# A change to a kernel

A Trainium2 kernel in raw Bass. Each change is traced through the code before it is run; then its result is given, and at the end why.

## The inputs

From the reference program:

~~~python
D_MODEL = 1024
BATCH = 1
SEQ = 512
DEPTH = 2
DEC_BATCH = 1
DEC_SEQ = 32
PAST_LEN = 512
CHUNK = 64
BAND_CHUNKS = 8
WINDOW_A = BAND_CHUNKS * CHUNK
HA = 8
DHA = 64
HB = 4
DHB = 64
HC = 4
DHC = 128
N_MEM = 256
REL_CLIP = 128
D_FF = 2816
QBLOCK = 128
D_MIX = HA * DHA + HB * 2 * DHB
D_IN = 3 * HA * DHA + 3 * HB * 2 * DHB
EPS = 1e-6
NEG_INF = -1e30
kernel_name = 'streaming_hybrid_band_diff_encoder'
_drawn_inputs = setup_inputs
def setup_inputs(seed: int = 0) -> dict:
    key = jax.random.key(seed)
    ks = jax.random.split(key, 21)
    def nrm(k, shape, scale):
        return jax.random.normal(k, shape, jnp.float32) * scale
    wa = min(WINDOW_A, PAST_LEN)
    return {
        'x_prompt': nrm(ks[0], (BATCH, SEQ, D_MODEL), 1.0),
        'x_sample': nrm(ks[1], (DEC_BATCH, DEC_SEQ, D_MODEL), 1.0),
        'mem_prompt': nrm(ks[2], (BATCH, N_MEM, D_MODEL), 1.0),
        'cache_a_k': nrm(ks[3], (DEPTH, DEC_BATCH, wa, HA, DHA), 1.0),
        'cache_a_v': nrm(ks[4], (DEPTH, DEC_BATCH, wa, HA, DHA), 1.0),
        'cache_b_k': nrm(ks[5], (DEPTH, DEC_BATCH, PAST_LEN, HB, 2, DHB), 1.0),
        'cache_b_v': nrm(ks[6], (DEPTH, DEC_BATCH, PAST_LEN, HB, 2 * DHB), 1.0),
        'cache_mem_k': nrm(ks[7], (DEPTH, DEC_BATCH, N_MEM, HC, DHC), 1.0),
        'cache_mem_v': nrm(ks[8], (DEPTH, DEC_BATCH, N_MEM, HC, DHC), 1.0),
        'norm_g': 1.0 + nrm(ks[9], (DEPTH, 8, D_MODEL), 0.05),
        'w_ffn_gu': nrm(ks[10], (DEPTH, 2, D_MODEL, 2 * D_FF), D_MODEL ** -0.5),
        'w_ffn_dn': nrm(ks[11], (DEPTH, 2, D_FF, D_MODEL), D_FF ** -0.5),
        'w_in': nrm(ks[12], (DEPTH, D_MODEL, D_IN), D_MODEL ** -0.5),
        'rel_bias': nrm(ks[13], (DEPTH, HA, 2 * REL_CLIP + 1), 0.1),
        'diff_lambda': nrm(ks[14], (DEPTH, 4, DHB), 0.1),
        'subln_g': 1.0 + nrm(ks[15], (DEPTH, 2 * DHB), 0.05),
        'w_out': nrm(ks[16], (DEPTH, D_MIX, D_MODEL), D_MIX ** -0.5),
        'mem_norm_g': 1.0 + nrm(ks[17], (DEPTH, D_MODEL), 0.05),
        'w_cq': nrm(ks[18], (DEPTH, D_MODEL, HC * DHC), D_MODEL ** -0.5),
        'w_ckv': nrm(ks[19], (DEPTH, D_MODEL, 2 * HC * DHC), D_MODEL ** -0.5),
        'w_co': nrm(ks[20], (DEPTH, HC * DHC, D_MODEL), (HC * DHC) ** -0.5),
    }
def setup_inputs(seed=0):
    import zlib
    import numpy as np
    out = dict(_drawn_inputs(seed))
    spreads = {}
    factors = {'rel_bias': 5.054}
    for name, (base, spread) in spreads.items():
        noise = np.random.default_rng([zlib.crc32(name.encode()), seed]).standard_normal(out[name].shape)
        drawn = base * np.exp(spread * noise) if base else spread * noise
        out[name] = __import__('jax').numpy.asarray(drawn.astype(out[name].dtype))
    for name, factor in factors.items():
        out[name] = (out[name] * factor).astype(out[name].dtype)
    return out
~~~

## The kernel

This version passes the check below. Parts that the changes do not touch are left out, as marked.

~~~python
import math
import numpy as np
import concourse.bass as bass
import concourse.mybir as mybir
F32 = mybir.dt.float32
F32R = mybir.dt.float32r
ACT = mybir.ActivationFunctionType
ALU = mybir.AluOpType
AX = mybir.AxisListType
DEPTH, D, DFF = 2, 1024, 2816
SEQ, SAMPLE, NMEM, PAST = 512, 32, 256, 512
T = SEQ + SAMPLE
H = T // 2
KD = D // 128
# ... lines 15 to 21 left out
GU, DN, IN, OUT, CKV, CQ, CO = 22, 8, 12, 4, 4, 2, 2
AT_IN = GU + DN
AT_OUT = AT_IN + IN
# ... lines 25 to 27 left out
AT_FFN = [0, AT_CO + CO]
PAIRS = AT_FFN[1] + GU + DN
# ... lines 30 to 44 left out
def half_of(half):
    return slice(0, T) if half is None else slice(half * H, half * H + H)
def rows_of(i):
    return 128 if i < NT else SAMPLE
def keys_of(unit):
    if unit["kind"] == "C":
        return NMEM
    return 128 * (unit["i"] + 1) if unit["i"] < NT else PAST + SAMPLE
LAG = 3
VALUE_LAG = 5
BANKS = 4
PLACES = {"A": 6, "B": 10, "C": 6}
ORDER = (0, 3, 1, 2, 4)
def schedule():
    n = {"slot": 0, "use": 0, "score": 0, "unit": 0, "biased": 0, "expd": 0, "turned": 0, "split": 0,
         "cache": 0, "combined": 0, "padded": 0}
    uses_all = []
    in_bank = [None] * BANKS
    padded = ([], [])
    probs_owner = {}
    n_probs = {"A": 0, "B": 0, "C": 0}
    def use(kind, wide=1, **more):
        if wide == 2 and n["slot"] % BANKS == BANKS - 1:
            n["slot"] += 1
        first = n["slot"] % BANKS
        held = [in_bank[first + w] for w in range(wide)]
        it = {"use": kind, "bank": first, "use_no": n["use"], **more}
        it["frees"] = [h for i, h in enumerate(held) if h is not None and h not in held[:i]]
        for w in range(wide):
            in_bank[first + w] = it
# ... lines 75 to 78 left out
    def run(units, caches, outs_after):
        turn_at = [t + LAG for t in range(len(units))]
        value_at = [t + VALUE_LAG for t in range(len(units))]
        steps = []
        for t in range(value_at[-1] + 2):
            uses = []
            for kind, tile in caches.get(t, []):
                uses.append(use("cache", of_kind=kind, tile=tile, cache=n["cache"]))
                n["cache"] += 1
            if t < len(units):
                u = units[t]
                u["unit"] = n["unit"]
                n["unit"] += 1
                u["scores"] = []
                for m in range(2 if u["kind"] == "B" else 1):
                    s = use("score", wide=2 if u["i"] == NT and u["kind"] != "C" else 1,
                            of=u, map=m, score=n["score"], expd=n["expd"], unit_here=t)
# ... lines 96 to 98 left out
                    n_probs[u["kind"]] += 1
                    s["before"] = probs_owner.get(s["place"])
                    probs_owner[s["place"]] = u
                    if u["kind"] != "C":
                        s["biased"] = n["biased"]
                        n["biased"] += 1
                    if u["kind"] == "A":
                        side = u["h"] % 2
                        s["pad"] = (side, len(padded[side]) % 2)
                        s["pad_free"] = padded[side][-2] if len(padded[side]) >= 2 else None
                        padded[side].append(s["use_no"])
                        s["padded"] = n["padded"]
                        n["padded"] += 1
                    u["scores"].append(s)
                    uses.append(s)
                if u["kind"] == "B":
                    u["combined"] = n["combined"]
                    n["combined"] += 1
                u["turn_copies"] = 2 if u["i"] == NT and u["kind"] != "C" else 1
                u["turned"] = n["turned"] + u["turn_copies"]
                n["turned"] += u["turn_copies"]
            for last, tiles in outs_after.items():
                if value_at[last] + 1 == t:
                    for tile in tiles:
                        uses.append(use("out", wide=2, tile=tile, split=n["split"]))
                        n["split"] += 1
            steps.append({
                "uses": uses,
                "turn": [u for at_, u in zip(turn_at, units) if at_ == t],
# ... lines 128 to 140 left out
OWN, CROSS, TOTAL, OWN_COUNT, USES, UNITS = schedule()
def build(nc, x_prompt, x_sample, mem_prompt, cache_a_k, cache_a_v, cache_b_k, cache_b_v,
# ... lines 143 to 158 left out
    kcb_t = place("kcb_t", [128, 4, PAST], offset=u_hi_at + 4 * T * 4)
    probs_more = place("probs_more", [128, 4, T], offset=u_lo_at + 4 * T * 4)
    y_ffn = place("y_ffn", [128, KD, T], offset=u_lo_at)
# ... lines 162 to 187 left out
    mapscale = place("mapscale", [128, 4])
# ... lines 189 to 193 left out
    q_pad = place("q_pad", [128, 2, 2, 128])
# ... lines 195 to 202 left out
    qk = place("qk", [128, 16, T])
# ... lines 204 to 208 left out
    kc_t = place("kc_t", [128, 4, PAST])
# ... lines 210 to 219 left out
    y_mix = place("y_mix", [128, KD, T], offset=arena)
# ... lines 221 to 255 left out
    w_hi_ready, w_lo_ready, chunk_done = sem("w_hi_ready"), sem("w_lo_ready"), sem("chunk_done")
# ... lines 257 to 261 left out
    x_turned, x_ready = sem("x_turned"), sem("x_ready")
# ... lines 263 to 268 left out
    y_normed = sem("y_normed")
# ... lines 270 to 278 left out
    slot_ready, biased, expd, combined = sem("slot_ready"), sem("biased"), sem("expd"), sem("combined")
    split_hi, split_lo, cache_kept = sem("split_hi"), sem("split_lo"), sem("cache_kept")
    negated, inverted = sem("negated"), sem("inverted")
    mapscaled = sem("mapscaled")
    turned, turned_kept, values_done, o_kept = sem("turned"), sem("turned_kept"), sem("values_done"), sem("o_kept")
# ... lines 284 to 291 left out
    q_padded = sem("q_padded")
# ... lines 293 to 302 left out
    def bank_ap(bank, rows, n, start=0):
        return flat[0:rows, bank * 512 + start:bank * 512 + start + n]
    def slot_ap(slot, rows, n, start=0):
# ... lines 306 to 315 left out
    def bank_free(it, l):
        if it["use"] == "cache":
            return cache_kept, l * TOTAL["cache"] + it["cache"] + 1
        if it["use"] == "out":
            return split_lo, l * TOTAL["split"] + it["split"] + 1
        if it["of"]["kind"] == "C":
            return expd, l * TOTAL["expd"] + it["expd"] + 1
        return biased, l * TOTAL["biased"] + it["biased"] + 1
# ... lines 324 to 329 stand in the diff
            return probs[:, place_, :]
        return square[:, place_ - 4, :] if place_ < 6 else probs_more[:, place_ - 6, :]
    def turned_home(u):
        n_ = u["unit"] % 4
        return probs_t[:, n_, :] if n_ < 2 else (sumsq, sumx)[n_ - 2][:, :]
    def settled(engine):
        engine.sem_inc(passed)
# ... lines 337 to 341 left out
    def _(sp):
        def load(pair, slot, src, first=False, n=8):
            if not first:
                sp.wait_ge(w_hi_ready, 2 * pair + slot - 1)
                sp.wait_ge(w_lo_ready, 2 * pair + slot - 1)
# ... lines 347 to 364 left out
        def tiles(base, w, pairs, start=0):
# ... lines 366 to 369 left out
        def load_cache_keys(l, g, k):
            index = g * 4 + k
            if index >= 2:
                sp.wait_ge(slot_ready, l * TOTAL["use"] + cache_use[index - 2] + 1)
            sp.dma_start(kc_nat[:, k % 2, :], k_cache[g][l][bass.ds(k * 128, 128), :]
                           ).then_inc(kc_loaded[k % 2], 16)
        def load_table(l, h):
            if h >= 2:
                sp.wait_ge(biased, l * TOTAL["biased"] + (h - 1) * (NT + 1))
# ... lines 379 to 382 left out
        for l in range(DEPTH):
# ... lines 384 to 387 left out
            sp.wait_ge(chunk_done, (l * PAIRS + AT_IN) * 2)
# ... lines 389 to 407 left out
            sp.wait_ge(values_done, l * TOTAL["unit"] + 8 * (NT + 1))
            sp.dma_start(vc[:, :, :], v_cache[1][l].rearrange("(k p) n -> p k n", p=128)).then_inc(vc_loaded, 16)
            sp.wait_ge(values_done, l * TOTAL["unit"] + 12 * (NT + 1))
# ... lines 411 to 426 left out
    def _(pool):
# ... lines 428 to 442 left out
        pool.memset(q_pad[:, :, :, :], 0.0).then_inc(consts, 1)
# ... lines 444 to 454 left out
        def store_keys(l, g, prompt, sample):
            pool.wait_ge(nat_kept, l * 32 + g * 16 + 8)
            settled(pool)
            pool.dma_start(prompt[l].rearrange("(i p) n -> p i n", p=128), k_nat[:, 0:NT, :]).then_inc(k_stored, 16)
            settled(pool)
            pool.dma_start(sample[l], k_nat[0:SAMPLE, NT, :]).then_inc(k_stored, 16)
        def store_values(l, g, prompt, sample):
            pool.wait_ge(nat_kept, l * 32 + g * 16 + 16)
            settled(pool)
            pool.dma_start(prompt[l].rearrange("(i p) n -> p i n", p=128),
                           v_nat[:, 0:NT, g * 512:(g + 1) * 512]).then_inc(v_stored, 16)
            settled(pool)
            pool.dma_start(sample[l], v_nat[0:SAMPLE, NT, g * 512:(g + 1) * 512]).then_inc(v_stored, 16)
        def pad_query(l, it):
            u, (side, place_) = it["of"], it["pad"]
            part = slice(64 * side, 64 * side + 64)
            tile = u["h"] // 2
            rows = rows_of(u["i"])
            if it["pad_free"] is not None:
                pool.wait_ge(slot_ready, l * TOTAL["use"] + it["pad_free"] + 1)
# ... lines 475 to 480 stand in the diff
            store_keys(l, 0, *k_outs[0])
            store_values(l, 0, *v_outs[0])
            store_keys(l, 1, *k_outs[1])
            pool.wait_ge(qk_kept, l * 16 + 16)
            settled(pool)
            for it in USES:
                if "pad" in it:
# ... lines 488 to 493 stand in the diff
            pool.wait_ge(kv_nat, l * 8 + 8)
            settled(pool)
            pool.dma_start(fl(p_mem_v)[l].rearrange("(k p) n -> p k n", p=128), mv_nat[:, :, :]).then_inc(mem_stored, 16)
            pool.wait_ge(mem_stored, l * 32 + 32)
        pool.wait_ge(k_stored, 64 * DEPTH)
        pool.wait_ge(v_stored, 64 * DEPTH)
        pool.wait_ge(mem_stored, 32 * DEPTH)
    @block.tensor
    def _(pe):
        def turn(out, src):
            rows = src.shape[0]
            return pe.transpose(out, src, ident[0:rows, 0:rows])
        def chunk(pair, slot, bank, inputs, blocks, first, last, count=None):
            pe.wait_ge(w_lo_ready, 2 * pair + slot + 1)
            for b, k in enumerate(blocks):
                if count:
                    count(k)
                product(slot, b, bank, inputs(k), first and b == 0, last and b == len(blocks) - 1)
            return pe_last[0]
        pe_last = [None]
        def product(slot, b, bank, xs, start, stop, half=None):
            hi, lo = xs
            wh = w_hi[:, slot, b * 128:(b + 1) * 128]
            wl = w_lo[:, slot, b * 128:(b + 1) * 128]
            n = hi.shape[-1]
            halves = [(0, H), (H, T)] if n == T else [(0, n)]
            for w, xx, s0, s1 in ((wh, hi, start, False), (wh, lo, False, False), (wl, hi, False, stop)):
                for part, (c0, c1) in enumerate(halves):
                    if half in (None, part):
                        pe_last[0] = pe.matmul(psum[:, bank + part, 0:c1 - c0], w, xx[:, c0:c1], start=s0, stop=s1)
        def half_chunk(pair, slot, bank, inputs, blocks, half, first, last, before=None):
            pe.wait_ge(w_lo_ready, 2 * pair + slot + 1)
# ... lines 526 to 555 left out
        def first_chunks(pair, q, norm_late=None, spread_late=None):
            def sweep(slot, bank, half, weight, part, first=False, last=False):
                for k in range(KD):
                    u = (u_hi, u_lo)[part]
                    pe.wait_ge((u_hi_ready, u_lo_ready)[part], 16 * q + 8 * half + k + 1)
# ... lines 561 to 567 left out
            pe.wait_ge(w_lo_ready, 2 * pair + 1)
# ... lines 569 to 573 left out
            pe.wait_ge(w_lo_ready, 2 * pair + 2)
# ... lines 575 to 580 left out
            sweep(0, 0, 1, w_hi, 1, last=True).then_inc(chunk_done, 1)
            sweep(1, 2, 1, w_lo, 0)
            sweep(1, 2, 1, w_hi, 1, last=True).then_inc(chunk_done, 1)
        def u_in(k):
            return u_hi[:, k, :], u_lo[:, k, :]
        def h_in(k):
            return h_hi[:, k, :], h_lo[:, k, :]
        def ffn(l, f):
# ... lines 589 to 592 left out
            def tile(pair, bank, local):
                for s in range(2):
                    pe.wait_ge((gate_scaled, up_scaled)[s], n * KF + local - 1)
                    chunk(pair, s, bank + 2 * s, u_in, range(KD), True, True).then_inc(chunk_done, 1)
            late_norms(base, q)
            chunk(base + 1, 0, 4, u_in, range(KD), True, True).then_inc(chunk_done, 1)
# ... lines 599 to 606 left out
            half_chunk(base + 1, 1, 6, u_in, range(KD), 1, True, True).then_inc(chunk_done, 1)
# ... lines 608 to 626 left out
            half_chunk(pair, 0, 2, h_in, range(DNB), 1, True, False, early).then_inc(chunk_done, 1)
            half_chunk(pair, 1, 2, h_in, range(DNB, KF), 1, False, True).then_inc(chunk_done, 1)
# ... lines 629 to 634 left out
        def down(l, st, n, pair, parity, m):
            if not (isinstance(m, int) and m < 2):
                pe.wait_ge(y_ready, l * Y_AT[4] + Y_AT[st] + m - 1)
# ... lines 638 to 643 stand in the diff
                    bank = it["bank"]
                    for held in it["frees"]:
                        pe.wait_ge(*bank_free(held, l))
                    if it["use"] == "cache":
# ... lines 648 to 651 left out
                        else:
                            pe.wait_ge(kc_loaded[tile % 2], l * 64 + 32 * (it["of_kind"] == "B") + 16 * (tile // 2 + 1))
                            src = kc_nat[:, tile % 2, :]
# ... lines 655 to 660 stand in the diff
                            pe.wait_ge(o_kept, l * TOTAL["unit"] + 2 * (NT + 1) * (it["tile"] + 1))
                        else:
                            pe.wait_ge(o_kept, l * TOTAL["unit"] + OWN_COUNT["unit"] + (NT + 1) * (it["tile"] + 1))
                        for i in range(NT + 1):
                            mm = turn(bank_ap(bank, 128, rows_of(i), i * 128),
                                      o_nat[0:rows_of(i), it["tile"] % 4, i, :])
# ... lines 667 to 669 left out
                for u in step["turn"]:
                    ub, rows = u["unit"] % 2, rows_of(u["i"])
                    if u["kind"] == "B":
                        pe.wait_ge(combined, l * TOTAL["combined"] + u["combined"] + 1)
                    else:
                        pe.wait_ge(expd, l * TOTAL["expd"] + u["scores"][0]["expd"] + 1)
                    if u["unit"] == 0:
                        pe.wait_ge(nat_kept, l * 32 + 32)
                    if u["unit"] >= 2:
                        pe.wait_ge(turned_kept, l * TOTAL["turned"] + UNITS[u["unit"] - 2]["turned"])
# ... lines 680 to 685 left out
                    mm.then_inc(turned, 1)
                for u in step["value"]:
                    ub, rows, h = u["unit"] % 2, rows_of(u["i"]), u["h"]
                    pe.wait_ge(turned_kept, l * TOTAL["turned"] + u["turned"])
                    if u["unit"] >= 2:
                        pe.wait_ge(o_kept, l * TOTAL["unit"] + u["unit"] - 1)
                    n = keys_of(u)
                    if u["i"] == NT:
                        if u["kind"] == "C":
                            pe.wait_ge(cmv_loaded, l * 16 + 16)
                        else:
                            pe.wait_ge(vc_loaded, l * 32 + (16 if u["kind"] == "A" else 32))
                    tiles = (n + 127) // 128
                    tile = h // 2 if u["kind"] == "A" else h
                    for k in range(tiles):
                        keys = min(128, n - k * 128)
                        at_ = tile * 128 + (512 if u["kind"] == "B" else 0)
# ... lines 703 to 712 left out
        def score(l, it, bank):
            u = it["of"]
            h, i = u["h"], u["i"]
            rows, frames = rows_of(i), slice(i * 128, i * 128 + rows_of(i))
            if u["kind"] == "C":
                if i == NT:
                    pe.wait_ge(cache_kept, l * TOTAL["cache"] + TOTAL["cache"])
                keys = (mk_t if i < NT else cmk_t)[:, h, :]
                return pe.matmul(bank_ap(bank, rows, NMEM), qc[:, h, frames], keys, start=True, stop=True)
            tile, base, cached = (h // 2, 0, 4) if u["kind"] == "A" else (h, 8, 8)
            if u["kind"] == "A":
                pe.wait_ge(q_padded, l * TOTAL["padded"] + it["padded"] + 1)
                part = slice(0, 128)
                q = q_pad[:, it["pad"][0], it["pad"][1], 0:rows]
            else:
                part = slice(64 * it["map"], 64 * it["map"] + 64)
                q = qk[part, base + tile, frames]
            k = qk[part, base + 4 + tile, :]
            if i < NT:
                return pe.matmul(bank_ap(bank, rows, keys_of(u)), q, k[:, 0:keys_of(u)], start=True, stop=True)
            pe.wait_ge(cache_kept, l * TOTAL["cache"] + cached)
            pe.matmul(bank_ap(bank, rows, PAST), q, (kc_t if u["kind"] == "A" else kcb_t)[part, tile, :], start=True, stop=True)
            return pe.matmul(bank_ap(bank, rows, SAMPLE, PAST), q, k[:, SEQ:T], start=True, stop=True)
        pe.wait_ge(iden, 2)
        pe.wait_ge(consts, 4)
        pe.wait_ge(setup_loaded, 80)
        for k in range(KD):
            turn(psum[:, 4, k * 18:(k + 1) * 18], gains_nat[:, k * 128:(k + 1) * 128])
        turn(psum[:, 4, KD * 18:KD * 18 + 2], sub_nat[:, :]).then_inc(setup_t, 1)
        pe.wait_ge(x_loaded, 32)
        for k in range(KD):
            if k >= 2:
                pe.wait_ge(x_ready, k - 1)
            for i in range(NT + 1):
                mm = turn(slot_ap(k % 2, 128, rows_of(i), i * 128),
                          x_nat[0:rows_of(i), i, k * 128:(k + 1) * 128])
            mm.then_inc(x_turned, 1)
        pe.wait_ge(x_ready, KD)
        pe.wait_ge(setup_vals, 5)
        for l in range(DEPTH):
            base = l * PAIRS
            ffn(l, 0)
            def turn_fresh(g, m):
                index = g * 8 + m - 4
                pe.wait_ge(fresh_ready, l * 24 + g * 12 + m + 1)
                par = m % 2
# ... lines 759 to 771 left out
            for g in range(2):
                for m in range(12):
# ... lines 774 to 777 left out
                    elif g or m >= 2:
                        chunk(base + AT_IN + g * 6 + m // 2, m % 2, in_bank(g, m), u_in, range(KD), True, True,
                              norms if (g, m) == (0, 2) else None).then_inc(chunk_done, 1)
# ... lines 781 to 783 left out
                        turn_fresh(g, m - 1)
                turn_fresh(g, 11)
            pe.wait_ge(fresh_ready, l * 24 + 24)
            pe.wait_ge(qk_kept, l * 16 + 16)
# ... lines 788 to 794 stand in the diff
                    for k in range(4 * (m - 5), 4 * (m - 4)):
                        if k >= 4:
                            pe.wait_ge(m_lo_ready, l * 8 + k - 3)
# ... lines 798 to 804 stand in the diff
                    pe.wait_ge(m_lo_ready, l * 8 + 8)
                    norm_y(l, 1, 0)
                    norm_y(l, 1, 1)
            pe.wait_ge(y_ready, y_count(l, 1, 7))
            for m in range(KD + 1):
                if m < KD:
                    if m >= 2:
                        pe.wait_ge(kv_kept, l * 8 + m - 1)
                    chunk(base + AT_CKV + m // 2, m % 2, m % 2, lambda k: (m_hi[:, k, :], m_lo[:, k, :]), range(KD),
                          True, True, count=memory_norms if m == 0 else None).then_inc(chunk_done, 1)
# ... lines 815 to 830 left out
            for m in range(2, 4):
# ... lines 832 to 835 left out
                chunk(base + AT_CQ + 1, m % 2, CQ_BANK[m], u_in, range(KD), True, True).then_inc(chunk_done, 1)
            pe.wait_ge(qc_ready, l * 4 + 4)
            attention(l, CROSS)
            pe.wait_ge(split_lo, (l + 1) * TOTAL["split"])
            def cross_out(m, bank, half=None):
                j, t = divmod(m, 2)
                pe.wait_ge(w_lo_ready, 2 * (base + AT_CO) + j + 1)
                for k in range(4):
                    product(j % 2, 2 * k + t, bank, u_in(k), k == 0, k == 3, half)
                if t and half != 0:
                    pe_last[0].then_inc(chunk_done, 1)
                else:
                    pe_last[0].then_inc(cross_tile, 1)
# ... lines 849 to 865 left out
        for i in range(NT + 1):
            pe.wait_ge(x_ready, 32 * DEPTH + (4 if i < 2 else 8))
# ... lines 868 to 873 left out
    def _(act):
        def copy(out, src, scale=1.0):
            return act.activation(out, src, ACT.Copy, scale=scale)
        def cut_hi(pair, slot, first=False, n=8):
            act.wait_ge(w_loaded[slot], 16 * (pair + 1))
            if not first:
                act.wait_ge(chunk_done, 2 * pair + slot - 1)
            copy(w_blocks(w_hi, slot, n), w_blocks(w_raw, slot, n)).then_inc(w_hi_ready, 1)
        def keep_y(y, l, st, p, post, bank):
            m, half = PIECES[st][p]
            cols = half_of(half)
            if m >= 2:
                before = (m - 2, half) if (m - 2, half) in PIECES[st] else (m - 2, None)
                act.wait_ge(y_summed, s_count(l, st, piece_of(st, *before)))
            if half is None:
                src, sq, dst = banks(bank), two(square[:, m % 2, :]), two(y[:, m, :])
            else:
                src, sq, dst = psum[:, bank + half, 0:H], square[:, m % 2, cols], y[:, m, cols]
            act.activation(sq, src, ACT.Square).then_inc(y_squared, 1)
            act.activation(dst, src, ACT.Copy, scale=gains[:, m, post:post + 1]).then_inc(y_ready, 1)
# ... lines 894 to 903 left out
        def high(q, half, k, gain):
            act.wait_ge(x_ready, 8 * q + (4 * half + k // 2 + 1 if q else k + 1))
            cols = half_of(half)
            act.activation(u_hi[:, k, cols], x[:, k, cols], ACT.Copy, scale=gains[:, k, gain:gain + 1]).then_inc(u_hi_ready, 1)
        def square_x(q, half, p):
            act.wait_ge(x_ready, 8 * q + (4 * half + p + 1 if q else 2 * p + 2))
            cols = half_of(half)
# ... lines 911 to 976 left out
        def attention(l, steps):
            for step in steps:
# ... lines 979 to 989 left out
                for it in step["uses"]:
# ... lines 991 to 995 left out
                    if u["kind"] == "C":
                        act.wait_ge(negated, l * 20 + it["unit_here"] + 1)
                        if it["before"]:
                            act.wait_ge(turned, l * TOTAL["unit"] + it["before"]["unit"] + 1)
                        act.activation(p, bank_ap(it["bank"], rows, n), ACT.Exp, bias=negmax[0:rows, s % 16:s % 16 + 1],
                                       accum_out=rowsum[0:rows, s % 16:s % 16 + 1]).then_inc(expd, 1)
                    else:
                        act.wait_ge(biased, l * TOTAL["biased"] + it["biased"] + 1)
# ... lines 1004 to 1015 left out
        def head_square(l, u):
            i, h, rows = u["i"], u["h"], rows_of(u["i"])
            act.wait_ge(o_kept, l * TOTAL["unit"] + u["unit"] + 1)
            if u["combined"]:
                act.wait_ge(head_sq, l * 20 + u["combined"])
            act.activation(headsquare[0:rows, :], o_nat[0:rows, h, i, :], ACT.Square,
                           accum_out=headsq[0:rows, h * (NT + 1) + i:h * (NT + 1) + i + 1]).then_inc(head_sq, 1)
        def out_high(l, it):
            tile = it["tile"]
            act.wait_ge(slot_ready, l * TOTAL["use"] + it["use_no"] + 1)
            copy(u_hi[:, tile, :], bank_ap(it["bank"], 128, T), scale=sub_gain[:, :] if tile >= 4 else 1.0).then_inc(split_hi, 1)
        def scale_table(l, h):
            act.wait_ge(biased, l * TOTAL["biased"] + (7 * 5 if h == 0 else 40 + 10 * (h - 1)))
# ... lines 1029 to 1039 left out
        for half in range(2):
# ... lines 1041 to 1046 left out
        for l in range(DEPTH):
# ... lines 1048 to 1050 left out
            for g in range(2):
                for m in range(12):
# ... lines 1053 to 1058 left out
                    if m < 8:
                        act.wait_ge(fresh_ready, l * 24 + g * 12 + m + 1)
                        copy(qk[:, g * 8 + m, :], fresh[:, m % 2, :], scale=0.125 if m < 4 else 1.0).then_inc(qk_kept, 1)
# ... lines 1062 to 1067 left out
            for m in range(KD):
# ... lines 1069 to 1075 left out
                    act.activation(memroot[:, :], memsq[:, :], ACT.Sqrt, bias=eps[:, :], scale=1.0 / D).then_inc(mem_root, 1)
                if m in (5, 6):
                    for k in range(4 * (m - 5), 4 * (m - 4)):
# ... lines 1079 to 1085 stand in the diff
            for m in range(KD):
                half, p = divmod(m, 4)
                cut_hi(base + AT_CKV + m // 2 + 1, m % 2)
# ... lines 1089 to 1102 left out
            def keep_cross(p):
                m, half = CO_PIECES[p]
                if half is None or half == 1:
                    if m % 2:
                        act.wait_ge(chunk_done, 2 * crossed + m // 2 + 1)
# ... lines 1108 to 1128 left out
        for i in range(NT + 1):
            act.wait_ge(y_kept, i + 1)
            dst = y_prompt[0, i * 128:(i + 1) * 128, :] if i < NT else y_sample[0]
            act.dma_start(dst, y_nat[0:rows_of(i), i % 2, :]).then_inc(y_stored[i % 2], 16)
# ... lines 1133 to 1135 left out
    def _(dve):
        def stt(out, a, scalar, b, op0, op1):
            return dve.scalar_tensor_tensor(out=out, in0=a, scalar=scalar, in1=b, op0=op0, op1=op1)
        def cut_lo(pair, slot, n=8):
            dve.wait_ge(w_hi_ready, 2 * pair + slot + 1)
            dve.tensor_tensor(w_blocks(w_lo, slot, n), w_blocks(w_raw, slot, n),
                              w_blocks(w_hi, slot, n).bitcast(F32), ALU.subtract).then_inc(w_lo_ready, 1)
        def add_y(l, st, p):
# ... lines 1144 to 1146 left out
            cols = half_of(half)
# ... lines 1148 to 1150 left out
            dve.tensor_tensor(sumsq[:, cols], square[:, 0, cols] if m == 1 else sumsq[:, cols], square[:, m % 2, cols],
                              ALU.add).then_inc(y_summed, 1)
# ... lines 1153 to 1155 left out
        def low(q, half, k, gain):
            cols = half_of(half)
            dve.wait_ge(u_hi_ready, 16 * q + 8 * half + k + 1)
            stt(u_lo[:, k, cols], x[:, k, cols], gains[:, k, gain:gain + 1], u_hi[:, k, cols].bitcast(F32),
                ALU.mult, ALU.subtract).then_inc(u_lo_ready, 1)
        def update_half(l, st, y, half, gain, between=None, later=None):
            q = 4 * l + st + 1
            cols = half_of(half)
            r = psum[:, R_BANK + half, 0:H].rearrange("p (o n) -> p o n", o=1).broadcast_to([128, 2, H])
            dve.wait_ge(y_spread, 8 * l + 2 * st + half + 1)
            for p in range(4):
                part = y[:, 2 * p:2 * p + 2, cols]
                dve.tensor_tensor(part, part, r, ALU.mult).then_inc(y_normed, 1)
                dve.wait_ge(y_normed, 8 * (q - 1) + 4 * half + p + 1)
                into = x[:, 2 * p:2 * p + 2, cols]
                dve.tensor_tensor(into, part, into, ALU.add).then_inc(x_ready, 1)
                if between:
                    between(p)
            if gain is not None:
                dve.wait_ge(x_ready, 8 * q + 4 * half + 4)
                for k in range(KD):
                    low(q, half, k, gain)
                    if later:
                        later(k)
        def fold_x(q, half):
            cols = half_of(half)
            s = SQ[q % 4]
            dve.wait_ge(x_squared, 8 * q + 4 * half + 4)
            dve.tensor_tensor(s[:, 0:4, cols], s[:, 0:4, cols], s[:, 4:8, cols], ALU.add).then_inc(x_summed, 1)
        def sum_x(q, half):
            cols = half_of(half)
# ... lines 1187 to 1189 left out
            dve.tensor_tensor(s[:, 0:2, cols], s[:, 0:2, cols], s[:, 2:4, cols], ALU.add).then_inc(x_summed, 1)
            dve.wait_ge(x_summed, n + 2)
            dve.tensor_tensor(sumx[:, cols], s[:, 0, cols], s[:, 1, cols], ALU.add).then_inc(x_summed, 1)
# ... lines 1193 to 1202 left out
        def ffn(l, f, gain):
# ... lines 1204 to 1206 left out
            def tile(pair, parity, local, n_next=8, first=False):
                dve.wait_ge(chunk_done, 2 * pair + 1)
# ... lines 1209 to 1211 left out
                dve.tensor_tensor(two(gate[:, parity, :]), banks(4 * parity), two(r_pre[:, :]), ALU.mult).then_inc(gate_scaled, 1)
                if not first:
                    cut_lo(pair + 1, 0, n_next)
                dve.wait_ge(chunk_done, 2 * pair + 2)
                dve.tensor_tensor(two(up[:, parity, :]), banks(4 * parity + 2), two(r_pre[:, :]), ALU.mult).then_inc(up_scaled, 1)
                dve.wait_ge(gate_silu, n * KF + local + 1)
                dve.wait_ge(up_scaled, n * KF + local + 1)
                dve.tensor_tensor(up[:, parity, :], up[:, parity, :], gate[:, parity, :], ALU.mult).then_inc(hidden, 1)
# ... lines 1220 to 1251 left out
            update_half(l, st, y_ffn, 0, gain if more else None, between, later)
            update_half(l, st, y_ffn, 1, gain if more else None)
            if more:
                late_sums(q + 1, after)
        def attention(l, steps):
            for t, step in enumerate(steps):
                for it in step["uses"]:
                    if it["use"] == "score":
                        bias(l, it)
                    elif it["use"] == "cache":
                        keys = {"A": kc_t, "B": kcb_t, "C": cmk_t}[it["of_kind"]]
# ... lines 1263 to 1271 stand in the diff
                    if it["use"] == "out" and it["tile"] < 4:
                        out_low(l, it)
        def out_low(l, it):
            tile = it["tile"]
            src = bank_ap(it["bank"], 128, T)
            dve.wait_ge(split_hi, l * TOTAL["split"] + it["split"] + 1)
            high = u_hi[:, tile, :].bitcast(F32)
            if tile >= 4:
                stt(u_lo[:, tile, :], src, sub_gain[:, :], high, ALU.mult, ALU.subtract).then_inc(split_lo, 1)
            else:
                dve.tensor_tensor(u_lo[:, tile, :], src, high, ALU.subtract).then_inc(split_lo, 1)
        def bias(l, it):
            u, s = it["of"], it["score"]
            rows, n = rows_of(u["i"]), keys_of(u)
            col = slice(s % 16, s % 16 + 1)
            dve.wait_ge(slot_ready, l * TOTAL["use"] + it["use_no"] + 1)
            if u["kind"] == "C":
                dve.reduce_max(negmax[0:rows, col], bank_ap(it["bank"], rows, n), AX.X, negate=True).then_inc(negated, 1)
                return
            if u["kind"] == "A":
# ... lines 1292 to 1296 left out
            if it["before"]:
                dve.wait_ge(turned, l * TOTAL["unit"] + it["before"]["unit"] + 1)
            settled(dve)
            start = PAST - 128 * u["i"]
# ... lines 1301 to 1320 stand in the diff
                dve.wait_ge(k_stored, l * 64 + 32)
            dve.wait_ge(fresh_turned, l * 16 + index + 1)
            into = k_nat[:, :, (m - 4) * 128:(m - 3) * 128] if m < 8 else \
                v_nat[:, :, g * 512 + (m - 8) * 128:g * 512 + (m - 7) * 128]
            src = flat[:, 2048 + par * 1024:2048 + par * 1024 + 640].rearrange("p (i n) -> p i n", n=128)
            dve.tensor_copy(into[:, 0:NT, :], src[:, 0:NT, :]).then_inc(nat_kept, 1)
            dve.tensor_copy(into[0:SAMPLE, NT, :], src[0:SAMPLE, NT, :]).then_inc(nat_kept, 1)
        def keep_values(l, u):
            i, h, s = u["i"], u["h"], u["scores"][0]["score"]
            rows = rows_of(i)
            col = slice(s % 16, s % 16 + 1)
            dve.wait_ge(values_done, l * TOTAL["unit"] + u["unit"] + 1)
            if u["kind"] != "B":
                dve.reciprocal(rowinv[0:rows, col], rowsum[0:rows, col]).then_inc(rowinverted, 1)
                dve.wait_ge(rowinverted, l * 60 + (u["unit"] if u["kind"] == "A" else u["unit"] - 20) + 1)
            if u["kind"] == "A":
                part = slice(64 * (h % 2), 64 * (h % 2) + 64)
                out = o_nat[0:rows, h // 2, i, part]
            else:
                part = slice(0, 128)
                out = o_nat[0:rows, h, i, :]
            dve.tensor_scalar(out, psum[0:rows, 6 + u["unit"] % 2, part], rowinv[0:rows, col], None,
                              ALU.mult).then_inc(o_kept, 1)
# ... lines 1344 to 1349 left out
        for n in range(2 * DEPTH):
            if n:
                dve.wait_ge(lam_dots, n)
            dve.tensor_tensor_reduce(out=lam_prod[:, :], in0=lam_in[:, n // 2, 2 * (n % 2), :],
                                     in1=lam_in[:, n // 2, 2 * (n % 2) + 1, :], scale=1.0, scalar=0.0,
                                     op0=ALU.mult, op1=ALU.add, accum_out=lam_dot[:, n:n + 1]).then_inc(lam_dots, 1)
# ... lines 1356 to 1363 left out
        for n in range(DEPTH):
            dve.tensor_scalar(sub_all[:, n:n + 1], psum[:, 4, KD * 18 + n:KD * 18 + n + 1], 1.0 - LAM_INIT[n], None,
                              ALU.mult).then_inc(setup_vals, 1)
# ... lines 1367 to 1370 left out
        for k in range(KD):
            dve.wait_ge(x_turned, k + 1)
            dve.tensor_copy(x[:, k, :], slot_ap(k % 2, 128, T)).then_inc(x_ready, 1)
        for half in range(2):
# ... lines 1375 to 1377 left out
        for l in range(DEPTH):
# ... lines 1379 to 1385 left out
            for n in (1, 7):
                dve.tensor_scalar(gains[:, :, n:n + 1], gains[:, :, n:n + 1], 0.5, None, ALU.mult).then_inc(gains_now, 1)
# ... lines 1388 to 1390 left out
            for g in range(2):
                for m in range(12):
# ... lines 1393 to 1396 left out
                    dve.wait_ge(chunk_done, 2 * (base + AT_IN) + w + 1)
# ... lines 1398 to 1526 left out
~~~

## The check

Each version is built for the chip and then run in the instruction-level simulator with its race detector on. The run must end, and the outputs must be finite and agree with the reference within bounds. A version can fail by a data race, a semaphore race, a deadlock, NaN or inf, wrong values, a read of memory that it has not written, or a refusal by the build. The simulator fills memory that was never written with NaN and refuses most reads of bytes that still belong to an earlier tile.

## Change 1, to the kernel above

~~~diff
--- before.py
+++ after.py
@@ -324,6 +324,7 @@
     def in_bank(g, m):
         return 6 if (g, m) == (0, 2) else 2 * (m % 2)
     CQ_BANK = (0, 2, 4, 2)
+    OUT_BANK = (4, 6, 0, 2, 0, 2, 0, 2)
     def probs_at(it):
         place_ = it["place"]
         if place_ < 4:
@@ -475,6 +476,14 @@
                 settled(pool)
             pool.tensor_copy(q_pad[part, side, place_, 0:rows], qk[part, tile, u["i"] * 128:u["i"] * 128 + rows]
                              ).then_inc(q_padded, 1)
+        def combine(l, u):
+            first, second = (probs_at(it) for it in u["scores"])
+            rows, n = rows_of(u["i"]), keys_of(u)
+            c = l * TOTAL["combined"] + u["combined"]
+            pool.wait_ge(mapscaled, c + 1)
+            settled(pool)
+            pool.scalar_tensor_tensor(out=first[0:rows, 0:n], in0=second[0:rows, 0:n], scalar=mapscale[0:rows, c % 2:c % 2 + 1],
+                                      in1=first[0:rows, 0:n], op0=ALU.mult, op1=ALU.add).then_inc(combined, 1)
         k_outs = [(fl(p_a_k), fl(s_a_k)), (fl2(p_b_k), fl2(s_b_k))]
         v_outs = [(fl(p_a_v), fl(s_a_v)), (fl(p_b_v), fl(s_b_v))]
         for l in range(DEPTH):
@@ -488,6 +497,9 @@
                     pad_query(l, it)
                     if it["biased"] == 5:
                         store_values(l, 1, *v_outs[1])
+            for u in UNITS:
+                if u["kind"] == "B":
+                    combine(l, u)
             pool.wait_ge(kv_nat, l * 8 + 4)
             settled(pool)
             pool.dma_start(fl(p_mem_k)[l].rearrange("(k p) n -> p k n", p=128), mk_nat[:, :, :]).then_inc(mem_stored, 16)
@@ -638,6 +650,17 @@
             chunk(pair, 0, 2 * parity, h_in, range(DNB), True, False).then_inc(chunk_done, 1)
             pe.wait_ge(h_lo_ready, (n + 1) * KF)
             chunk(pair, 1, 2 * parity, h_in, range(DNB, KF), False, True).then_inc(chunk_done, 1)
+        def early_out(l):
+            pair = l * PAIRS + AT_OUT
+            pe.wait_ge(split_lo, l * TOTAL["split"] + 4)
+            for m in range(2):
+                if m == 0:
+                    pe.wait_ge(turned_kept, l * TOTAL["turned"] + OWN_COUNT["turned"])
+                else:
+                    pe.wait_ge(o_kept, l * TOTAL["unit"] + OWN_COUNT["unit"])
+                pe.wait_ge(w_lo_ready, 2 * pair + m + 1)
+                for k in range(4):
+                    product(m, k, OUT_BANK[m], u_in(k), k == 0, False)
         def attention(l, steps):
             for step in steps:
                 for it in step["uses"]:
@@ -655,6 +678,8 @@
                         for m in range(4):
                             mm = turn(bank_ap(bank, 128, 128, m * 128), src[:, m * 128:(m + 1) * 128])
                     elif it["use"] == "out":
+                        if it["tile"] == 4:
+                            early_out(l)
                         if it["tile"] >= 4:
                             pe.wait_ge(head_normed, l * 8 + 2 * (it["tile"] - 3))
                         elif it["use_no"] < OWN_COUNT["use"]:
@@ -788,7 +813,7 @@
             attention(l, OWN)
             pe.wait_ge(split_lo, l * TOTAL["split"] + OWN_COUNT["split"])
             for m in range(KD):
-                if m >= 2:
+                if m >= 4:
                     pe.wait_ge(y_ready, y_count(l, 1, m - 2))
                 if m in (5, 6):
                     pe.wait_ge(mem_normed, l * 2 + 2)
@@ -798,7 +823,11 @@
                         for i in range(2):
                             mm = turn(psum[:, 4 + k % 4, i * 128:(i + 1) * 128], mem[:, i, k * 128:(k + 1) * 128])
                         mm.then_inc(mem_turned, 1)
-                chunk(base + AT_OUT + m // 2, m % 2, 2 * (m % 2), u_in, range(KD), True, True).then_inc(chunk_done, 1)
+                if m >= 2:
+                    pe.wait_ge(w_lo_ready, 2 * (base + AT_OUT) + m + 1)
+                for k in range(0 if m >= 2 else 4, KD):
+                    product(m % 2, k, OUT_BANK[m], u_in(k), k == 0, k == KD - 1)
+                pe_last[0].then_inc(chunk_done, 1)
             def memory_norms(k):
                 pe.wait_ge(m_lo_ready, l * 8 + k + 1)
                 if k == 3:
@@ -1079,7 +1108,7 @@
                         act.wait_ge(mem_turned, l * 8 + k + 1)
                         act.activation(m_hi[:, k, :], psum[:, 4 + k % 4, 0:NMEM], ACT.Copy, scale=gains[:, k, 9:10]).then_inc(m_hi_ready, 1)
                 act.wait_ge(chunk_done, 2 * (base + AT_OUT) + m + 1)
-                keep_y(y_mix, l, 1, m, 3, 2 * (m % 2))
+                keep_y(y_mix, l, 1, m, 3, OUT_BANK[m])
                 cut_hi(base + AT_OUT + m // 2 + 1, m % 2)
             root_of_y(l, 1, 0)
             root_of_y(l, 1, 1)
@@ -1263,9 +1292,9 @@
                         dve.wait_ge(slot_ready, l * TOTAL["use"] + it["use_no"] + 1)
                         dve.tensor_copy(keys[:, :, it["tile"] * 128:(it["tile"] + 1) * 128],
                                         bank_ap(it["bank"], 128, 512).rearrange("p (m n) -> p m n", m=4)).then_inc(cache_kept, 1)
-                for u in steps[t + 1]["turn"] if t + 1 < len(steps) else []:
+                for u in steps[t + 2]["turn"] if t + 2 < len(steps) else []:
                     if u["kind"] == "B":
-                        combine(l, u)
+                        map_scale(l, u)
                 for u in step["value"]:
                     keep_values(l, u)
                 for it in step["uses"]:
@@ -1301,20 +1330,18 @@
             dve.tensor_tensor_reduce(out=probs_at(it)[0:rows, 0:n], in0=bank_ap(it["bank"], rows, n),
                                      in1=table[0:rows, head % 2, start:start + n], scale=-1.0, scalar=3e38,
                                      op0=ALU.add, op1=ALU.min, accum_out=negmax[0:rows, col]).then_inc(biased, 1)
-        def combine(l, u):
+        def map_scale(l, u):
             s0, s1 = (it["score"] for it in u["scores"])
-            first, second = (probs_at(it) for it in u["scores"])
-            rows, n = rows_of(u["i"]), keys_of(u)
+            rows = rows_of(u["i"])
             c = l * TOTAL["combined"] + u["combined"]
             par = u["combined"] % 2
             dve.wait_ge(expd, l * TOTAL["expd"] + u["scores"][1]["expd"] + 1)
             dve.reciprocal(rowinv[0:rows, s0 % 16:s0 % 16 + 2], rowsum[0:rows, s0 % 16:s0 % 16 + 2]).then_inc(inverted, 1)
             dve.wait_ge(inverted, c + 1)
+            if c >= 2:
+                dve.wait_ge(combined, c - 1)
             stt(mapscale[0:rows, par:par + 1], rowsum[0:rows, s0 % 16:s0 % 16 + 1], neglam[0:rows, :],
                 rowinv[0:rows, s1 % 16:s1 % 16 + 1], ALU.mult, ALU.mult).then_inc(mapscaled, 1)
-            dve.wait_ge(mapscaled, c + 1)
-            stt(first[0:rows, 0:n], second[0:rows, 0:n], mapscale[0:rows, par:par + 1],
-                first[0:rows, 0:n], ALU.mult, ALU.add).then_inc(combined, 1)
         def keep_nat(l, g, m):
             index, par = g * 8 + m - 4, m % 2
             if g == 1 and m == 4:
~~~

### Trace

1. Hunks in order.
 - `OUT_BANK = (4, 6, 0, 2, 0, 2, 0, 2)`: bank pairs of the eight mixer output tiles.
 - Pool `combine`: waits `mapscaled`, reads `mapscale` and the second map's probs, updates the first map's probs, increments `combined`.
 - Pool loop over B `UNITS`, after the pads and before `kv_nat`.
 - PE `early_out`: k = 0..3 of tiles 0 and 1 into banks 4-5 and 6-7. Waits `split_lo`, `turned_kept`, `o_kept`, `w_lo_ready`.
 - Call of it at the "out" use with tile 4.
 - `y_ready` wait from m >= 4 instead of m >= 2.
 - `chunk` replaced by a weight wait plus `product` calls.
 - ACT `keep_y` reads `OUT_BANK[m]`.
 - DVE looks at `steps[t + 2]["turn"]` and calls `map_scale`.
 - `map_scale` gains a wait on `combined` and loses the large update with its `mapscaled` wait.

2. `OUT_BANK` against `product`. With n == T, `halves` gives part 0 and part 1 at `bank + part`, each 272 fp32 columns, inside one 512-column bank. Tile 0 fills banks 4 and 5, tile 1 fills 6 and 7, and the others stay in 0..3. `keep_y` with `half` None reads `banks(bank)` from the same table. Producer and consumer agree for all eight m.

3. Pool operands. `first` and `second` come from `probs_at`: `probs`, `square` or `probs_more`, all SBUF. `mapscale` is SBUF, [128, 4]. No PSUM operand reaches Pool, so the GpSimd prohibition in the Trainium skill's PSUM page is kept. Both maps and the scalar start at partition 0. The arithmetic is the multiply and add that DVE did. The Trainium skill does not say that this op is barred on GpSimd.

4. Who writes Pool's inputs? ACT writes both maps by Exp. `map_scale` waits `expd` for `scores[1]`, later than `scores[0]` on the ACT FIFO, then its last instruction increments `mapscaled`. Pool waits `c + 1`, so it follows both exponentials and the scalar. For c = 0 it waits for 1, for c = 19 it waits for 20, for layer 1's first (c = 20) it waits for 21. Column: DVE uses `u["combined"] % 2`, Pool uses `c % 2`. Four B heads times five units is 20 per layer, an even number, so the columns match.

5. Can `mapscale` be overwritten under Pool? At c = 2 DVE waits `combined >= 1`, meaning index 0 is finished; it last read column 0. At c = 3 it waits 2, at c = 20 it waits 19, meaning index 18 is done, also column 0. The guard is exact. The increments come from one engine in order, and the count is monotone.

6. Who reads Pool's output? PE `turn` for B waits `combined >= l * TOTAL["combined"] + u["combined"] + 1`, now raised when Pool completes. Reuse of a place passes through `it["before"]` and `turned`, in DVE `bias` and in the ACT Exp path. `turned` for that unit follows PE's `combined` wait, so Pool's reads of the second map are covered too. `square` as `keep_y` scratch and `probs_more` as upper `u_lo` tiles are reached only after PE work following those turns. Those reuses are ordered.

7. Does the earlier DVE position deadlock? LAG is 3, so `steps[t + 2]["turn"]` is unit t - 1, where it was t - 2. The first turn is in step 3, so skipping steps 0 and 1 loses nothing; the last turn step exceeds 1 and is reached by t + 2. At DVE step t the needed `expd` is of unit t - 1, an ACT Exp of step t - 1, whose `bias` DVE issued in step t - 1. The ACT lines 979-989 are left out; the printed `head_square` waits `o_kept`, supplied by `keep_values` in a DVE step no later than that one if it follows the unit's value step. PE turns unit t - 4 at step t - 1, and its map scale was issued at DVE step t - 3. No printed edge points back.

8. Does Pool reach `combine` in time? The loop stands after all pads. Pads are only for kind A, numbered before B. Each pad waits only for an older padded score's `slot_ready`, and the `store_values` in the middle waits `nat_kept`, complete before attention by PE's and DVE's preceding work. Then c advances: Pool c needs DVE map scale c, which needs Pool c - 2. The chain descends and terminates. The `kv_nat` stores come later than B anyway.

9. The removed DVE self-wait on `mapscaled`. `rowinv` columns s0 % 16 and the next recur after eight B units. By c, DVE has already waited at c - 1 for `combined` through c - 3, which includes c - 8's scale. B scores start at 40, so s0 is even and s0 % 16 + 2 never exceeds 16. `keep_values` of unit t - 5 is at most eight columns away from unit t - 1, so no column collides. The DVE page warning about same-engine reads is met by `dve.wait_ge(inverted, c + 1)` before the scale reads `rowinv`. ACT's later `rowsum` writes sit behind `biased` or, for kind C, `negated` increments, which DVE issues after the map scale's reads.

10. `early_out` inputs. Tiles 0..3 are splits 0..3 of the layer; `split_lo >= l * TOTAL["split"] + 4` covers u_lo and, through `split_hi`, u_hi. The region shared with `kcb_t` and `probs_more` begins four tiles in and is not read here. Weights: `w_lo_ready >= 2 * pair + m + 1` is the wait `chunk` made. The first OUT pair's cut lies in left-out lines; the printed ACT OUT loop cuts only `AT_OUT + m // 2 + 1`, so pair AT_OUT is cut elsewhere, and the IN loop ahead of attention is the fitting place. This is not fully visible.

11. Banks 4-7 at `early_out`. Values are read from `6 + u["unit"] % 2`; all keepers are finished at `o_kept >= l * TOTAL["unit"] + OWN_COUNT["unit"]`. The turn destination lines 680-685 are left out, but the `turned_kept` wait covers every turned copy in OWN. Tile 4 needs the B heads, and steps run to `value_at[-1] + 1`, after the last turn and value. The remaining out uses wrap within BANKS = 4, that is banks 0..3. The half-finished sums survive: a first flag clears only its own bank by the Trainium skill's PSUM page, and no printed write touches 4..7 before they resume.

12. Resumed loop. m = 0: k = 4..7, `k == 0` is False, so no clear; stop at k = 7. m = 1 is the same. m = 2 into bank 0, m = 3 into bank 2: these held the last out tiles, released by the OWN `split_lo` wait. m = 4 waits for piece 2's `y_ready` and reuses bank 0; m = 5 waits for piece 3 and reuses bank 2; m = 7 waits for piece 5. Each wait names the last user. `chunk_done` is still raised once per m.

13. Memory transposes at m = 5 write banks 4..7, now also tiles 0 and 1. The m = 5 `y_ready` wait covers pieces 0..3 and precedes them, so ACT has read both pairs. At m = 6 the existing `m_lo_ready` waits guard reuse. ACT handles `mem_turned` before `keep_y` of m = 5, while PE at m = 5 needs only piece 3: no cycle. Weight slot 0 for m = 2 needs `chunk_done` of m = 0, which precedes it.

14. No fault follows from the printed lines. The riskiest new access is the early accumulation into banks 4-7; the pair of waits on `turned_kept` and `o_kept` closes its start, and the `y_ready` wait at m = 5 closes its end. Pool's update is closed by `mapscaled` before and `combined` after. The residual risk lies in unseen ACT ordering and the first OUT weight cut. The forecast is a pass.

Verdict before the run: it passes the check (chance of passing: 84 in 100).

### Result

The version was refused by the build.

~~~text
ValueError: I-974: Engine Pool is invalid for TensorScalarPtr instruction. Must be DVE. A scalar_tensor_tensor runs only on the Vector engine (DVE), and the compiler refuses the program. Use nc.vector.scalar_tensor_tensor
  line 1551, in kernel: build(nc, *args)
  line 427, in build: @block.gpsimd
  line 502, in _: combine(l, u)
  line 485, in combine: pool.scalar_tensor_tensor(out=first[0:rows, 0:n], in0=second[0:rows, 0:n], scalar=mapscale[0:rows, c % 2:c % 2 + 1],
~~~

## Trying a fix

The build rejects the instruction itself: `TensorScalarPtr` on engine Pool "Must be DVE", and the message says `scalar_tensor_tensor` runs only there. The call at line 485 is the one in the new Pool `combine`, reached from line 502 for the first B unit, so the refusal comes before any ordering is tested. Moving DVE's fused multiply and add to Pool set it off; step 3 checked memory space and partitions but not the engine's instruction set. The repair must compute `first + second * mapscale` on Pool without that form. Two `tensor_tensor` instructions do so, with the scalar column broadcast over n. The add reads what the multiply wrote, so a completion semaphore belongs between them. Sending the update back to DVE would undo the change's aim. No other printed Pool line uses this form.

~~~diff
--- before.py
+++ after.py
@@ -281,4 +281,5 @@
     negated, inverted = sem("negated"), sem("inverted")
     mapscaled = sem("mapscaled")
+    second_scaled = sem("second_scaled")
     turned, turned_kept, values_done, o_kept = sem("turned"), sem("turned_kept"), sem("values_done"), sem("o_kept")
     head_sq, head_root, head_inv, head_normed = sem("head_sq"), sem("head_root"), sem("head_inv"), sem("head_normed")
@@ -483,6 +484,9 @@
             pool.wait_ge(mapscaled, c + 1)
             settled(pool)
-            pool.scalar_tensor_tensor(out=first[0:rows, 0:n], in0=second[0:rows, 0:n], scalar=mapscale[0:rows, c % 2:c % 2 + 1],
-                                      in1=first[0:rows, 0:n], op0=ALU.mult, op1=ALU.add).then_inc(combined, 1)
+            factor = mapscale[0:rows, c % 2:c % 2 + 1].broadcast_to([rows, n])
+            pool.tensor_tensor(second[0:rows, 0:n], second[0:rows, 0:n], factor, ALU.mult).then_inc(second_scaled, 1)
+            pool.wait_ge(second_scaled, c + 1)
+            settled(pool)
+            pool.tensor_tensor(first[0:rows, 0:n], second[0:rows, 0:n], first[0:rows, 0:n], ALU.add).then_inc(combined, 1)
         k_outs = [(fl(p_a_k), fl(s_a_k)), (fl2(p_b_k), fl2(s_b_k))]
         v_outs = [(fl(p_a_v), fl(s_a_v)), (fl(p_b_v), fl(s_b_v))]
~~~

Both replacements are plain two-input operations on SBUF operands starting at partition 0, with the same products and sums. Overwriting the second map is safe: its later reuse passes through `combined` and `turned`. `second_scaled` rises once per unit, so `c + 1` is exact in both layers. The new risks are one more semaphore, the step-0 broadcast operand on Pool, and an ordering fault that the refusal hid; none shows in the printed lines, so a pass is favoured. Chance of passing: 77 in 100.

The patched version passed the check.

The run confirms that the build accepts `tensor_tensor` on Pool with `mapscale` broadcast over n, and that the values and the order hold in the simulator; the patched version was not run on a chip. The patch cures the fault for the check and keeps the update on Pool. It gives up the fused form for two instructions with a wait between them. No run tested whether that wait or its `settled(pool)` is needed.

## Why change 1 failed

The deciding rule comes from the message: the fused `scalar_tensor_tensor` belongs to the Vector engine. Shapes, values, waits and semaphore counts play no part in the refusal. Before the change this update went through DVE's `stt`, which resolves to `dve.scalar_tensor_tensor`, so the operation stood on the engine that has it.

On a chip. The build refuses this version, so no program exists and nothing reaches a chip.

The trace in hindsight. Step 3 went wrong. It tested the operands for memory and start partition, then took a ban not found as permission. The printed code gave a warning: the printed calls of this form go through DVE's `stt`, while Pool's printed compute calls before the change are `pool.memset` and `pool.tensor_copy`. The GPSIMD page of the Trainium skill names a `TENSOR_TENSOR` add for that engine, which is evidence for a plain two-input operation and not for the fused form with a per-partition scalar.

Step 14 then found no fault, forecast a pass and placed the riskiest access in banks 4-7, although the unproved Pool operation came first. The refusal left the ordering untested. The patched version keeps the waits on `mapscaled` and `combined`, the look at `steps[t + 2]["turn"]` and the whole of `early_out`, and it passes. So the conclusions of steps 4 to 8 and 10 to 13, that these accesses are ordered and nothing deadlocks, hold in the simulator, as does the removal of the DVE self-wait in step 9.

To carry over. When a change moves a compute call to another engine, check that this operation, with its scalar form, is legal on that engine before tracing its waits. Neither legal operand memory nor a failure to find a ban establishes it; `scalar_tensor_tensor` is for the Vector engine only.
